# A change to a kernel

A Trainium2 kernel in raw Bass. Each change is traced through the code before it is run; then its result is given, and at the end why.

## The inputs

From the reference program:

~~~python
D_MODEL = 1024
BATCH = 1
SEQ = 512
DEPTH = 2
DEC_BATCH = 8
DEC_SEQ = 1
PAST_LEN = 2048
PAGE_SIZE = 128
N_MIXERS = 2
N_GMLP = (DEPTH + 1) // 2
N_ATT = DEPTH // 2
CHUNK = 128
GMLP_WIDTH = 2 * D_MODEL
GMLP_GROUPS = 8
GMLP_GROUP_DIM = GMLP_WIDTH // GMLP_GROUPS
N_HEADS = 16
HEAD_DIM = D_MODEL // N_HEADS
N_KV_HEADS = 4
GROUP = N_HEADS // N_KV_HEADS
IDX_HEADS = 8
IDX_DIM = 64
TOPK_MAX = 256
Q_BLOCK = 128
ROPE_THETA = 10000.0
IDX_SCALE = (IDX_DIM ** -0.5) * (IDX_HEADS ** -0.5)
ATT_SIZES = (N_HEADS * HEAD_DIM, N_KV_HEADS * HEAD_DIM, N_KV_HEADS * HEAD_DIM,
             IDX_HEADS * IDX_DIM, IDX_DIM, IDX_HEADS)
ATT_PROJ = sum(ATT_SIZES)
PEER_HEADS = 8
N_KEYS = 128
N_EXPERTS = N_KEYS * N_KEYS
PEER_TOPK = 16
PEER_KEY_DIM = 256
PEER_HALF = PEER_KEY_DIM // 2
PEER_BLOCK = 128
EPS = 1e-6
kernel_name = "gmlp_dsa_peer_hybrid_step"
~~~

The reference program's inputs, by name, type and shape:

~~~text
x_prompt: float32 [1, 512, 1024]
x_sample: float32 [8, 1, 1024]
cache_k: float32 [1, 160, 128, 4, 64]
cache_v: float32 [1, 160, 128, 4, 64]
cache_idx_k: float32 [1, 160, 128, 64]
page_table: int32 [8, 16]
norm_mix_g: float32 [2, 1024]
norm_ffn_g: float32 [2, 1024]
gmlp_w_in: float32 [1, 1024, 4096]
gmlp_v_g: float32 [1, 2048]
gmlp_w_s: float32 [1, 8, 128, 128]
gmlp_b_s: float32 [1, 8, 128]
gmlp_w_out: float32 [1, 2048, 1024]
att_w_in: float32 [1, 1024, 2120]
att_q_norm_g: float32 [1, 64]
att_k_norm_g: float32 [1, 64]
att_idx_k_norm_g: float32 [1, 64]
att_w_out: float32 [1, 1024, 1024]
peer_w_q: float32 [2, 1024, 2048]
peer_sub_k1: float32 [2, 128, 128]
peer_sub_k2: float32 [2, 128, 128]
peer_u: float32 [2, 16384, 1024]
peer_v: float32 [2, 16384, 1024]
~~~

## The kernel

This version passes the check below. Parts that the changes do not touch are left out, as marked.

~~~python
import math
from contextlib import ExitStack
import numpy as np
import concourse.bass as bass
from concourse import mybir
F32 = mybir.dt.float32
F32R = mybir.dt.float32r
BF16 = mybir.dt.bfloat16
U32 = mybir.dt.uint32
I32 = mybir.dt.int32
ALU = mybir.AluOpType
ACT = mybir.ActivationFunctionType
AX = mybir.AxisListType.X
P = 128
D = 1024
KC = D // P
TP, TS = 512, 8
T = TP + TS
HT = T // 2
# ... lines 20 to 25 left out
NHEAD, NKV, HD, IH = 16, 4, 64, 8
# ... lines 27 to 40 left out
RB = 4
GRP = 8
LOW = -3.0e38
PHASES = [("v_in", VT), ("u_in", VT), ("w_out", VT), ("q0", HTN), ("s0", NK), ("y0", NK),
          ("att", 20), ("ao", 8), ("q1", HTN), ("s1", NK), ("y1", NK)]
BASE = {}
N_SLABS = 0
for _name, _n in PHASES:
    BASE[_name] = N_SLABS
# ... lines 50 to 58 left out
class Count:
    def __init__(self):
        self.at = 0
    def up(self, by=1):
# ... lines 63 to 70 stand in the diff
SK = PAST + 1
UNIT = 4
NU = PAGES // UNIT
UK = UNIT * P
IDX_SCALE = (HD ** -0.5) * (IH ** -0.5)
KEEP_P, KEEP_S = 128, 256
LANES = P // TS
ITEMS = 4 * NHEAD
DIGITS = 32 // 4 + 3
# ... lines 80 to 86 stand in the diff
VSTAGES = 2 * VSTEPS
def build(nc, a, outs, layers=2):
    LAST_L = layers - 1
    stop_slab = N_SLABS if layers == 2 else BASE["att"]
    es = ExitStack()
    with es:
        def sem(name):
            return es.enter_context(nc.semaphore(name))
        START = 16512
        def at(name, shape, dt, offset):
            assert offset + int(np.prod(shape[1:])) * mybir.dt.size(dt) <= 212800, (name, offset)
            return nc.alloc_sbuf_tensor_at(name, shape, dt, offset=START + offset)
# ... lines 99 to 136 left out
        take = region()
# ... lines 138 to 156 left out
        take = region()
# ... lines 158 to 197 left out
        rows = [take(f"rows{r}", [P, D]) for r in range(RB)]
# ... lines 199 to 211 left out
        take = region()
        abuf, gbuf = [None] * 2, [None] * 2
        abuf[0], gbuf[0] = take("abuf0", [P, GRP, ND]), take("gbuf0", [P, NG, GRP, TG])
        assert take.end <= sc_at
        y_hi = [take("y_hi0", [P, GRP, ND], F32R), h_hi]
        y_lo = [take("y_lo0", [P, GRP, ND], F32R), h_lo]
        v_out = take("v_out", [P, D])
        assert take.end <= y_tail
        take = region(gates_at)
        abuf[1], gbuf[1] = take("abuf1", [P, GRP, ND]), take("gbuf1", [P, NG, GRP, TG])
        assert take.end <= gates_end
        take = region()
        kiT = take("kiT", [P, T])
        wiT = take("wiT", [P, T])
        qi_at = take.end
# ... lines 227 to 232 stand in the diff
        nmx = take("nmx", [P, 64])
        psums = take("psums", [P, 64])
        rinv = take("rinv", [P, 64])
        m8 = take("m8", [P, 3, 8])
        qiM = take("qiM", [P, TS * (HD + 8)])
        assert take.end >= sq_at + 4 * KC * T
        t_at = take.end
# ... lines 240 to 249 left out
        after_tiles = take.end
# ... lines 251 to 257 left out
        pT_s = again_take("pT_s", [P, PAGES, P])
        take = region(max(after_tiles, again_take.end))
# ... lines 260 to 286 left out
        vquad = [take(f"vquad{r}", [P, 4, VPAGES, 2 * P]) for r in range(VSLOTS)]
        tableB = take("tableB", [P, TS * PAGES], I32)
        rstdA = take("rstdA", [P, T])
# ... lines 290 to 300 left out
        acc = es.enter_context(nc.psum_tensor("acc", [P, 2, 2, 512], F32))
# ... lines 302 to 306 left out
        raw_loaded = [sem(f"raw_loaded{r}") for r in range(4)]
        hi_done, lo_done, slab_done = sem("hi_done"), sem("lo_done"), sem("slab_done")
        acc_free_dve, acc_free_act = sem("acc_free_dve"), sem("acc_free_act")
# ... lines 310 to 338 left out
        first_loaded = sem("first_loaded")
        stored = sem("stored")
        att_loaded, sqh_done, traw_done = sem("att_loaded"), sem("sqh_done"), sem("traw_done")
# ... lines 342 to 347 stand in the diff
        prep_done, prep_taken = sem("prep_done"), sem("prep_taken")
        idx_done, relu_done, idx_added = sem("idx_done"), sem("relu_done"), sem("idx_added")
        unit_loaded = [sem(f"unit_loaded{r}") for r in range(4)]
        unit_used = sem("unit_used")
        vquad_loaded = [sem(f"vquad_loaded{r}") for r in range(VSLOTS)]
        vquad_gathered = [sem(f"vquad_gathered{r}") for r in range(VSLOTS)]
        vquad_used, pageP_done = sem("vquad_used"), sem("pageP_done")
# ... lines 355 to 361 left out
        digit_done = sem("digit_done")
        s_max_done, s_exp_done, s_prob_done = sem("s_max_done"), sem("s_exp_done"), sem("s_prob_done")
        s_ptr_done, s_pT_done = sem("s_ptr_done"), sem("s_pT_done")
# ... lines 365 to 372 stand in the diff
        STEPS_OF = [((b + 1) * P - max(b * P, D0)) // HG for b in range(NDB)]
        STEP0 = [sum(STEPS_OF[:b]) for b in range(NDB)]
        ROUTE_SLABS = [20, 16, 16, 16]
# ... lines 376 to 392 left out
        def _(sp):
            def load(n, r):
                sp.dma_start(raw[r][:], a["slabs"][n].rearrange("p (c m) -> p c m", c=KC)).then_inc(
                    raw_loaded[r], 16)
            sp.dma_start(x[:, 0:4], a["xT"][:, 0:4]).then_inc(x_first, 16)
            sp.dma_start(x[:, 4:8], a["xT"][:, 4:8]).then_inc(x_loaded, 16)
            for r in range(4):
                load(r, r)
            sp.dma_start(ident[:], a["ident"]).then_inc(loaded, 16)
            sp.dma_start(iota[:], a["iota"]).then_inc(loaded, 16)
            sp.dma_start(vgain[:], a["vgain"].partition_broadcast(P)).then_inc(loaded, 16)
            sp.dma_start(mbias[:].rearrange("p g t -> p (g t)"), a["mbias"].partition_broadcast(P)).then_inc(loaded, 16)
            sp.dma_start(wsT[:], a["wsT"]).then_inc(loaded, 16)
            sp.dma_start(wdiag[:], a["wdiag"]).then_inc(loaded, 16)
            sp.dma_start(subk[:, 0:2, :], a["subk"][:, 0:2, :]).then_inc(subk_loaded, 16)
            sp.dma_start(subk[:, 2:4, :], a["subk"][:, 2:4, :]).then_inc(subk_loaded, 16)
            sp.dma_start(wcaus[:], a["wcaus"]).then_inc(loaded, 16)
            sp.dma_start(weye[:], a["weye"]).then_inc(loaded, 16)
            sp.dma_start(sel_t[:], a["sel_t"]).then_inc(loaded, 16)
            sp.dma_start(sel_p[:], a["sel_p"]).then_inc(loaded, 16)
            def next_load(q, r):
                sp.wait_ge(slab_done, q * 4 + (r - 3))
                load(q * 4 + r, r)
# ... lines 416 to 419 left out
            def peer_loads(l, last):
                q0 = BASE[f"s{l}"] // 4
                H0 = l * 2 * NG
                done = [0]
                def step(q, r):
                    next_load(q + (q0 + 1), r)
                    n = q * 4 + r
                    sp.wait_ge(acc_free_act, n + (l * NK + 3))
                    sp.dma_start(act_d[l][n], gelu[:, r % 2, :]).then_inc(act_stored[r % 2], 16)
# ... lines 429 to 433 left out
                def store_gates(chunk, cpar, taken):
                    sp.wait_ge(gate_taken, taken)
                    sp.dma_start(gate_d[l][chunk], gout[cpar][:]).then_inc(gate_stored[cpar], 16)
                for b in range(NDB):
                    steps(ROUTE_SLABS[b])
                    if b == 0:
                        sp.wait_ge(route_done, l * NDB + 1)
                        sp.dma_start(route_d[l], route[0:D0]).then_inc(route_stored, 16)
                        sp.wait_ge(route_stored, 16 * (l + 1))
# ... lines 443 to 457 left out
            def page(b, u, j):
                at_page = b * PAGES + u * UNIT + j
                return sp.value_load(tableB[0:1, at_page:at_page + 1], min_val=0, max_val=NPOOL - 1)
            loads(4, BASE["s0"] + 4)
            def load_unit(k):
                u, b = divmod(k, TS)
                pages = [page(b, u, j) for j in range(UNIT)]
                sp.wait_ge(unit_used, k + 1)
                for j in range(UNIT):
                    sp.dma_start(unit[k % 4][:, j, :], a["ck"][bass.ds(pages[j], 1)].squeeze(0)).then_inc(
                        unit_loaded[k % 4], 16)
            def load_index_keys(u):
                for b in range(SP_SAMPLES):
                    for j in range(UNIT):
                        value = page(b, u, j)
                        sp.dma_start(ik[:, u, b, j, :], a["cki"][bass.ds(value, 1)].squeeze(0)).then_inc(ik_loaded[u], 16)
            def load_values(s):
                half, step = divmod(s, VSTEPS)
                if s >= VSLOTS:
                    sp.wait_ge(vquad_used, s - VSLOTS + 1)
                for b in range(4):
                    value = page(4 * half + b, 0, step * VPAGES)
                    sp.dma_start(vquad[s % VSLOTS][:, b, 0, :], a["cv"][bass.ds(value, 1)].squeeze(0)).then_inc(
                        vquad_loaded[s % VSLOTS], 16)
# ... lines 482 to 493 stand in the diff
                sp.wait_ge(ik_used, STEPS + 1)
                for s in range(VSLOTS):
                    load_values(s)
                sp.wait_ge(unit_used, 4 + STEPS)
                for r in range(2, 4):
                    next_load(BASE["ao"] // 4, r)
                for s in range(VSLOTS, VSTAGES):
                    load_values(s)
                loads(BASE["ao"] + 4, BASE["s1"] + 4)
                peer_loads(1, N_SLABS)
        @block.tensor
        def _(pe):
            def slab(n, r, par, m_hi, m_lo, start=True, stop=True, free=None, made=None):
                pe.wait_ge(hi_done, n + 1)
                pe.wait_ge(lo_done, n + 1)
# ... lines 509 to 519 left out
                last.then_inc(slab_done, 1)
            def dense(n, r, par, m_hi, m_lo, free, made=None):
                pe.wait_ge(hi_done, n + 1)
                pe.wait_ge(lo_done, n + 1)
# ... lines 524 to 529 left out
                last.then_inc(slab_done, 1)
# ... lines 531 to 550 left out
            def v_steps(n, first):
                for r in range(4):
# ... lines 553 to 557 left out
                    if not (first and r == 0):
                        m = n + r - 1
                        pe.wait_ge(acc_free_dve, m + 3)
# ... lines 561 to 566 left out
            pe.wait_ge(acc_free_dve, VT + 2)
# ... lines 568 to 609 left out
            def peer(l):
                base = BASE[f"s{l}"]
# ... lines 612 to 616 left out
                def s_only(count):
                    end = done[0] + count
# ... lines 619 to 640 left out
                pe.wait_ge(acc_free_dve, DVE_TILES[f"q{l}"] + HTN + 2)
# ... lines 642 to 699 left out
                base = BASE[f"y{l}"]
# ... lines 701 to 713 left out
            def attention():
                base = BASE["att"]
                norm_at = [0]
                n_rot = [0]
                D0 = DVE_TILES["att"]
                def after(s):
                    kind, j = TILES[s]
                    par = s % 2
                    if kind not in ROPED:
                        return
                    pe.wait_ge(traw_done, n_rot[0] + 1)
                    if kind in NORMED:
                        pe.wait_ge(sqh_done, norm_at[0] + 1)
                        pe.wait_ge(hs_taken, norm_at[0])
                        for half in range(2):
                            last = pe.matmul(misc[:, half, 0:HT], headones[:], sqh[par][:, half * HT:(half + 1) * HT],
                                             start=True, stop=True)
                        last.then_inc(hs_done, 1)
                        norm_at[0] += 1
                    for half in range(2):
                        last = pe.matmul(acc[:, par, half, 0:HT], rot[:], traw[par][:, half * HT:(half + 1) * HT],
# ... lines 735 to 741 stand in the diff
                        sums(2)
# ... lines 743 to 750 stand in the diff
                pe.matmul(misc[0:HD, 3, 0:TS], sel8[:], wiT[0:IH, TP:T], start=True, stop=True).then_inc(prep_done, 1)
                pe.wait_ge(qi_ready, 1)
                def index_of(i):
                    b, h = 1 + i // IH, i % IH
# ... lines 755 to 757 left out
                    pe.matmul(acc[:, 0, i % 2, 0:(b + 1) * P], qiT[p0:p0 + HD, h // 2, b * P:(b + 1) * P],
                              kiT[p0:p0 + HD, 0:(b + 1) * P], start=True, stop=True).then_inc(idx_done, 1)
                for k in range(STEPS):
                    u, b = divmod(k, TS)
                    if k % 2 == 0 and k < 3 * IH:
# ... lines 763 to 769 left out
                    for half in range(2):
                        rows = slice(half * HD, (half + 1) * HD)
                        last = pe.matmul((acc[0:HD, 1, u % 2, 0:UK // 2] if half == 0 else misc[0:HD, u % 2, 0:UK // 2]
# ... lines 773 to 776 left out
                pe.wait_ge(s_relu_done, 2 * (NU - 1))
# ... lines 778 to 782 left out
                for u in range(NU + 1):
                    n = UK if u < NU else 1
                    pe.wait_ge(s_relu_done, 2 * NU + 1)
# ... lines 786 to 790 left out
                pe.wait_ge(s_score_taken, NU + 1)
# ... lines 792 to 805 left out
                pe.wait_ge(s_log_taken, NU - 1)
# ... lines 807 to 811 left out
                pe.wait_ge(s_log_taken, NU + 1)
                pe.wait_ge(relu_done, 3 * IH)
                for j in range(2):
                    for b, (t0, w) in enumerate(BLOCK):
                        bank = misc[0:w, 2 + j, b * P:(b + 1) * P] if b < 4 else acc[0:w, 0, 0, j * P:(j + 1) * P]
                        last = pe.transpose(bank, vA[:, j, t0:t0 + w], ident[:])
# ... lines 818 to 820 left out
                for k in range(NU):
                    if k >= 2:
                        pe.wait_ge(s_pT_done, k - 1)
                    for j in range(UNIT):
                        g = k * UNIT + j
                        last = pe.transpose(misc[:, 2 + k % 2, j * P:(j + 1) * P], logits[:, g * P:(g + 1) * P], ident[:])
# ... lines 827 to 845 stand in the diff
                            last.then_inc(s_pv_done, 1)
                def log_of(i):
                    b, h = divmod(i, NHEAD)
                    p0 = (h % 2) * HD
                    pe.matmul(log_bank[i % 3][:, 0:(b + 1) * P], qA[p0:p0 + HD, h // 2, b * P:(b + 1) * P],
                              kT2[p0:p0 + HD, h // 4, 0:(b + 1) * P], start=True, stop=True).then_inc(log_done, 1)
                def turn(i):
# ... lines 853 to 858 left out
                    for k in range(b + 1):
                        last = pe.transpose(acc[:, 1, i % 2, k * P:(k + 1) * P], prob[i % 5][:, k * P:(k + 1) * P],
# ... lines 861 to 871 left out
                def block_output(b):
                    pe.wait_ge(o_done, NHEAD * (b + 1))
                    pe.wait_ge(pT_done, min(NHEAD * (b + 1) + 1, ITEMS))
                    for k in range(8):
                        last = pe.transpose(acc[:, 1, k // 4, (k % 4) * P:(k % 4 + 1) * P], o_tok[:, k * P:(k + 1) * P],
# ... lines 877 to 879 left out
                pe.wait_ge(s_pT_done, NU + 1)
                for i in range(ITEMS + 5):
                    if i >= NHEAD + 4 and (i - 4) % NHEAD == 0:
                        block_output((i - 4) // NHEAD - 1)
                    if i % 2 == 0 and i < ITEMS:
                        if i >= 2:
                            pe.wait_ge(log_taken, i - 1)
                        log_of(i)
                        log_of(i + 1)
                    if 3 <= i < ITEMS + 3:
# ... lines 890 to 897 stand in the diff
                last.then_inc(oS_turned, 1)
                pe.wait_ge(oT_lo, 8)
                pe.wait_ge(oS_done, 2)
            linear("q0", 1)
            pe.wait_ge(h_lo_done, KC)
            peer(0)
            if layers == 2:
                attention()
                linear("ao")
# ... lines 907 to 910 left out
        def _(act):
            step = Count()
            for par in range(2):
                act.sem_inc(act_stored[par], 16)
                act.sem_inc(gate_stored[par], 16)
            def split(q, r, first=False):
                act.wait_ge(raw_loaded[r], q * 16 + 16)
                if not first:
                    act.wait_ge(slab_done, q * 4 + (r - 3))
                act.activation(w_hi[r][:], raw[r][:], ACT.Copy).then_inc(hi_done, 1)
            def ahead(q, r, last=False, first=False):
                if not last:
                    split(q + 1 if r >= 2 else q, (r + 2) % 4, first)
            def square(k, c):
                act.activation(sq[:, c, :], x[:, c, :], ACT.Square).then_inc(sq_done, 1)
            def gained(k, c):
                act.activation((h_hi if k in (0, 2) else xg_hi)[:, c, :], x[:, c, :], ACT.Copy,
                               scale=gains[:, k, c:c + 1]).then_inc(xg_hi_done, 1)
            def root(k):
                act.wait_ge(sumsq_done, k + 1)
                act.activation(rms[:].rearrange("p (h t) -> p h t", h=2), misc[:, 0:2, 0:HT], ACT.Sqrt, bias=eps,
                               scale=1.0 / D).then_inc(rms_done, 1)
# ... lines 933 to 992 left out
            for f in range(VT):
                if f == 0:
                    act.wait_ge(vnorm_done, NB)
                    act.dma_start(outs["chunk_v"], vtok[0:TS, 4, :]).then_inc(vout, 16)
                    act.wait_ge(slab_done, BASE["w_out"])
                act.wait_ge(g_done, f + 1)
                act.activation(g_hi[:, f, :], u[:, f, :], ACT.Copy).then_inc(g_hi_done, 1)
            def plain(phase, last=False):
                q0 = BASE[phase] // 4
# ... lines 1002 to 1005 left out
            for s in range(16):
                ahead(BASE["w_out"] // 4 + s // 4, s % 4)
                if s % 2 and s >= 3:
                    c = (s - 3) // 2
                    act.wait_ge(acc_free_dve, DVE_TILES["w_out"] + c + 3)
                    gained(1, c)
                    square(1, c)
            act.wait_ge(acc_free_dve, DVE_TILES["w_out"] + KC + 2)
# ... lines 1014 to 1016 left out
            def peer(l):
                q0 = BASE[f"s{l}"] // 4
# ... lines 1019 to 1021 left out
                def s_step(q, r):
# ... lines 1023 to 1025 left out
                    act.wait_ge(slab_done, n + (B0 + 1))
                    act.wait_ge(act_stored[par], (q * 2 + (l * NK // 2 + r // 2 + 1)) * 16)
                    act.activation(gelu[:, par, :], acc[:, 0, par, 0:ND], ACT.Gelu_apprx_tanh).then_inc(acc_free_act, 1)
# ... lines 1029 to 1123 left out
                for j in range(J):
# ... lines 1125 to 1128 left out
                    for c in range(GRP):
                        n = j * GRP + c
                        ahead(yq0 + n // 4, n % 4, last=l == LAST_L and n >= NK - 2)
                        if j + 1 < J:
                            if c == 0:
                                act.wait_ge(slab_done, j * GRP + BASE[f"y{l}"])
                            hi_part(j + 1, c, 1 - par)
                        if l < LAST_L and n >= NK - 4:
                            act.wait_ge(acc_free_dve, DVE_TILES[f"y{l}"] + n - 2 + 3)
# ... lines 1138 to 1141 left out
            def attention():
                base = BASE["att"]
                q0 = base // 4
                n_norm = [0]
                def after(s):
                    if TILES[s][0] in NORMED:
                        act.wait_ge(hs_taken, n_norm[0] + 1)
                        if n_norm[0] >= 2:
                            act.wait_ge(rrms_used, n_norm[0] - 1)
                        act.activation(rms_h[n_norm[0] % 2][:], ms_h[:], ACT.Sqrt, bias=eps).then_inc(rms_h_done, 1)
                        n_norm[0] += 1
# ... lines 1153 to 1162 left out
                def load_index_keys(s):
                    u, b = s // 4, SP_SAMPLES + s % 4
                    if b < TS:
                        for j in range(UNIT):
# ... lines 1167 to 1187 stand in the diff
                def take_index(u):
                    if u < NU:
                        n = UK
                        keys = relu_s[:, u * UK:u * UK + n].rearrange("p (j h x) -> p j h x", j=UNIT, h=2)
                        act.activation(keys[:, :, 0], acc[0:HD, 1, u % 2, 0:UK // 2].rearrange(
                            "p (j x) -> p j x", j=UNIT), ACT.Relu).then_inc(s_relu_done, 1)
                        act.activation(keys[:, :, 1], misc[0:HD, u % 2, 0:UK // 2].rearrange(
                            "p (j x) -> p j x", j=UNIT), ACT.Relu).then_inc(s_relu_done, 1)
                    else:
                        act.activation(relu_s[:, PAST:SK], acc[0:HD, 1, 0, 0:1], ACT.Relu).then_inc(s_relu_done, 1)
# ... lines 1198 to 1204 stand in the diff
                        n = (2 + k // IH) * P
                        act.wait_ge(idx_done, k + 1)
                        if k >= 2:
                            act.wait_ge(idx_added, k - 1)
                        act.activation(relu[k % 2][:, 0:n], acc[:, 0, k % 2, 0:n], ACT.Relu).then_inc(relu_done, 1)
# ... lines 1210 to 1212 left out
                act.wait_ge(ik_used, STEPS + 1)
                take_index(NU)
                for u in range(NU + 1):
# ... lines 1216 to 1221 stand in the diff
                        take_logits(k // TS, UK)
                    if k % 2 == 0 and 2 <= k and k + 3 < STEPS:
                        load_unit(k + 3)
                act.wait_ge(s_new_done, 1)
                take_logits(NU, 1)
# ... lines 1227 to 1230 left out
                act.activation(v_tok[0:TS, 4, :], acc[0:TS, 0, 0, 0:2 * P], ACT.Copy).then_inc(prep_taken, 1)
                act.wait_ge(s_max_done, 1)
                act.activation(logits[:], logits[:], ACT.Exp, bias=smx[:, 1:2], scale=HD ** -0.5,
                               accum_out=smx[:, 2:3]).then_inc(s_exp_done, 1)
                for k in range(NU + 1):
                    act.wait_ge(s_ptr_done, k + 1)
                    if k < NU:
                        act.activation(pT_s[:, 4 * k:4 * k + 4, :], misc[:, 2 + k % 2, :].rearrange(
# ... lines 1239 to 1241 left out
                def exp_of(i):
# ... lines 1243 to 1245 left out
                    act.activation(prob[i % 5][:, 0:n], prob[i % 5][:, 0:n], ACT.Exp, bias=nmx[:, i:i + 1],
                                   scale=-1.0, accum_out=psums[:, i:i + 1]).then_inc(exp_done, 1)
# ... lines 1248 to 1254 left out
                for i in range(ITEMS + 5):
                    if i >= NHEAD + 4 and (i - 4) % NHEAD == 0:
                        b = (i - 4) // NHEAD - 1
                        for k in range(2):
                            act.wait_ge(oT_done, 2 * b + k + 1)
                            act.activation(h_hi[:, 4 * k:4 * k + 4, b * P:(b + 1) * P],
                                           acc[:, 1, k, :].rearrange("p (k t) -> p k t", t=P), ACT.Copy).then_inc(
# ... lines 1262 to 1283 left out
                for s in range(8):
                    ahead(BASE["ao"] // 4 + s // 4, s % 4)
                    if s >= 2:
                        act.wait_ge(acc_free_dve, DVE_TILES["ao"] + s - 2 + 3)
                        gained(3, s - 2)
                        square(3, s - 2)
                for c in range(6, KC):
                    act.wait_ge(acc_free_dve, DVE_TILES["ao"] + c + 3)
# ... lines 1292 to 1294 left out
            if layers == 2:
                act.wait_ge(acc_free_dve, DVE_TILES["att"] - 2 + 3)
                square(2, 6)
                act.wait_ge(acc_free_dve, DVE_TILES["att"] + 2)
# ... lines 1299 to 1305 left out
        def _(dve):
            step = Count()
            dve.sem_inc(acc_free_dve, 2)
            dve.sem_inc(acc_free_act, 2)
            dve.sem_inc(gate_taken, 2)
            dve.sem_inc(unit_used, 4)
# ... lines 1312 to 1327 left out
            def halves(t):
                return t.rearrange("p (h t) -> p h t", h=2)
# ... lines 1330 to 1348 left out
            def v_steps(n, first):
                for r in range(4):
                    dve.wait_ge(slab_done, n + r + 1)
                    if not first or r >= 2:
                        dve.wait_ge(vtr_done, n + r - 1)
                    dve.tensor_tensor(halves(vT[:, r % 2, :]), acc[:, r % 2, :, 0:HT], halves(rstd[:]),
                                      ALU.mult).then_inc(acc_free_dve, 1)
# ... lines 1356 to 1358 left out
            def take_u(f):
                n = BASE["u_in"] + f
                dve.wait_ge(slab_done, n + 1)
                dve.tensor_tensor(halves(u[:, f, :]), acc[:, n % 2, :, 0:HT], halves(rstd[:]),
                                  ALU.mult).then_inc(acc_free_dve, 1)
                dve.wait_ge(acc_free_dve, DVE_TILES["u_in"] + f + 3)
# ... lines 1365 to 1399 left out
            for m in range(8):
                dve.wait_ge(slab_done, BASE["w_out"] + 2 * m + 2)
                dve.tensor_tensor(halves(x[:, m, :]), halves(x[:, m, :]), acc[:, m % 2, :, 0:HT], ALU.add).then_inc(
                    acc_free_dve, 1)
                dve.wait_ge(acc_free_dve, DVE_TILES["w_out"] + m + 3)
# ... lines 1405 to 1410 left out
            def q_tiles(l):
                k = 2 * l + 1
                root(k, rstd[:])
                for n in range(HTN):
                    dve.wait_ge(slab_done, BASE[f"q{l}"] + n + 1)
                    dve.tensor_tensor(halves(qT[:, n, :]), acc[:, n % 2, :, 0:HT], halves(rstd[:]),
                                      ALU.mult).then_inc(acc_free_dve, 1)
# ... lines 1418 to 1439 left out
            def chosen(w, heads, values, scratch, kv, ki, kf, sums, sums2, tv, tp, td, rw, rwf, place, pick, out,
# ... lines 1441 to 1443 left out
                dve.tensor_copy(kf[0:w].rearrange("p (s h) k -> p s h k", s=2),
                                ki[0:w].rearrange("p (h s) k -> p s h k", s=2)).then_inc(dve_step, step.up())
# ... lines 1446 to 1568 left out
            def peer(l):
# ... lines 1570 to 1575 left out
                dve.wait_ge(acc_free_dve, DVE_TILES[f"q{l}"] + HTN + 2)
# ... lines 1577 to 1624 left out
                def weight_low(n):
                    r = n % 4
                    dve.wait_ge(hi_done, n + 1)
                    dve.wait_ge(lo_done, n)
# ... lines 1629 to 1639 left out
                for n in range(NK):
# ... lines 1641 to 1652 left out
                    dve.wait_ge(slab_done, BASE[f"y{l}"] + n + 1)
                    dve.wait_ge(acc_free_dve, DVE_TILES[f"y{l}"] + n + 2 - GRP + 1)
                    dve.tensor_tensor(x[:, c, D0:TP], x[:, c, D0:TP], acc[:, 0, c % 2, 0:ND],
                                      ALU.add).then_inc(acc_free_dve, 1)
                    if l < LAST_L and n >= NK - 3:
                        dve.wait_ge(acc_free_dve, DVE_TILES[f"y{l}"] + n + 3)
# ... lines 1659 to 1661 left out
            def attention():
                base = BASE["att"]
# ... lines 1664 to 1671 left out
                dve.sem_inc(sel_ready, 1)
                root(2, rstdA[:])
                dve.tensor_tensor(rstd2[:], rstdA[:], rstdA[:], ALU.mult).then_inc(dve_step, step.up())
                dve.wait_ge(dve_step, step.at)
                dve.wait_ge(att_loaded, 16 * N_ATT)
                def after(s):
                    kind, j = TILES[s]
                    par = s % 2
                    if kind not in ROPED:
                        return
                    if kind in NORMED:
                        dve.wait_ge(hs_done, n_norm[0] + 1)
                        dve.scalar_tensor_tensor(halves(ms_h[:]), misc[:, 0:2, 0:HT], 1.0 / HD, halves(rstd2[:]),
                                                 ALU.mult, ALU.mult).then_inc(hs_taken, 1)
                    n = n_rot[0]
                    dve.wait_ge(rot_done, n + 1)
                    dve.tensor_tensor(halves(rb[:]), acc[:, par, :, 0:HT], halves(sinT[:]), ALU.mult).then_inc(
                        acc_free_dve, 1)
                    dve.wait_ge(acc_free_dve, DVE_TILES["att"] + s + 3)
                    dve.wait_ge(ra_done, n + 1)
                    if kind in NORMED:
                        dve.tensor_tensor(ra[n % 2][:], ra[n % 2][:], rb[:], ALU.add).then_inc(ra_used, 1)
                        dve.wait_ge(rms_h_done, n_norm[0] + 1)
                        r = rms_h[n_norm[0] % 2]
                        dve.reciprocal(r[:], r[:]).then_inc(rrms_done, 1)
                        n_norm[0] += 1
                    else:
                        dve.tensor_tensor(dest[kind](j), ra[n % 2][:], rb[:], ALU.add).then_inc(ra_used, 1)
                        dve.wait_ge(ra_used, n + 1)
# ... lines 1701 to 1711 stand in the diff
                                                 ALU.mult, ALU.mult).then_inc(traw_done, 1)
                        dve.wait_ge(traw_done, n_traw[0] + 1)
                        n_traw[0] += 1
                    elif kind in ROPED:
                        dve.tensor_tensor(halves(traw[par][:]), src, halves(rstdA[:]), ALU.mult).then_inc(traw_done, 1)
                        dve.wait_ge(traw_done, n_traw[0] + 1)
                        n_traw[0] += 1
                    if s:
                        after(s - 1)
                    if kind not in ROPED:
                        dve.tensor_tensor(halves(dest[kind](j)), src, halves(rstdA[:]), ALU.mult).then_inc(
# ... lines 1723 to 1730 stand in the diff
                qi_rows = diag(qiM[:], HD + 8)
                for half in range(2):
                    for odd in range(2):
                        dve.tensor_copy(qi_rows[half * HD:(half + 1) * HD, :, odd:8:2],
                                        qiT[odd * HD:(odd + 1) * HD, :, TP:T].rearrange("d i b -> d b i")).then_inc(
                            dve_step, step.up())
                dve.wait_ge(dve_step, step.at)
                dve.sem_inc(qi_ready, 1)
                dve.wait_ge(prep_done, 1)
                dve.tensor_scalar(wi_tok[:].rearrange("p b h -> p (b h)"), misc[:, 2, 0:4 * IH], IDX_SCALE, None,
# ... lines 1741 to 1746 left out
                dve.sem_inc(prep_taken, 1)
                dve.wait_ge(qM_clear, 1)
                for h in range(NHEAD):
                    p, kk, odd = h // 8, h // 4 % 2, h % 2
                    dve.tensor_copy(diag(qM[:, p, :], P + 16)[kk * HD:(kk + 1) * HD, :, h],
                                    qA[odd * HD:(odd + 1) * HD, h // 2, TP:T]).then_inc(dve_step, step.up())
                for p in range(2):
                    for kk in range(2):
                        dve.tensor_copy(knew[kk * HD:(kk + 1) * HD, p, :],
                                        kT2[kk * HD:(kk + 1) * HD, 2 * p + kk, TP:T]).then_inc(dve_step, step.up())
                dve.wait_ge(dve_step, step.at)
                dve.sem_inc(qM_ready, 1)
# ... lines 1759 to 1775 left out
                def search():
# ... lines 1777 to 1779 left out
                    dve.wait_ge(s_score_taken, NU + 1)
# ... lines 1781 to 1820 left out
                dve.wait_ge(idx_added, 3 * IH)
# ... lines 1822 to 1829 left out
                dve.wait_ge(s_log_taken, NU + 1)
# ... lines 1831 to 1844 left out
                def biased(i):
# ... lines 1846 to 1850 left out
                    dve.tensor_tensor_reduce(out=prob[i % 5][:, 0:n], in0=log_bank[i % 3][:, 0:n], in1=idxs[:, b, 0:n],
                                             scale=-(HD ** -0.5), scalar=-LOW, op0=ALU.add, op1=ALU.min,
# ... lines 1853 to 1880 left out
                for m in range(8):
                    dve.wait_ge(slab_done, BASE["ao"] + m + 1)
                    dve.tensor_tensor(halves(x[:, m, :]), halves(x[:, m, :]), acc[:, m % 2, :, 0:HT], ALU.add).then_inc(
                        acc_free_dve, 1)
                    dve.wait_ge(acc_free_dve, DVE_TILES["ao"] + m + 3)
# ... lines 1886 to 1893 left out
            if layers == 2:
                dve.wait_ge(acc_free_dve, DVE_TILES["att"] + 2)
# ... lines 1896 to 1898 left out
        def _(pool):
            def split(q, r):
                pool.wait_ge(hi_done, q * 4 + (r + 1))
                pool.tensor_tensor(w_lo[r][:], raw[r][:], w_hi[r][:].bitcast(F32), ALU.subtract).then_inc(
                    lo_done, 1)
            def ahead(q, r, last=False):
                if not last:
                    split(q + 1 if r >= 2 else q, (r + 2) % 4)
# ... lines 1907 to 1916 left out
            def peer(l):
                q0 = BASE[f"s{l}"] // 4
# ... lines 1919 to 1939 left out
                for n in range(2 * NK):
                    if n < NK or n >= 2 * NK - 2:
                        if n >= NK and l < LAST_L:
                            pool.wait_ge(lo_done, BASE[f"y{l}"] + n - NK + 2)
                        ahead(q0 + n // 4, n % 4, last=l == LAST_L and n >= 2 * NK - 2)
# ... lines 1945 to 1950 left out
            if layers == 2:
                pool.wait_ge(acc_free_dve, DVE_TILES["att"] + 2)
# ... lines 1953 to 1960 left out
                def scale(s):
                    if s in normed:
                        n, m = normed[s]
                        kind, j = TILES[s]
                        pool.wait_ge(ra_used, n + 1)
# ... lines 1966 to 1974 stand in the diff
                        n = n_ra[0]
                        pool.wait_ge(traw_done, n + 1)
                        if n >= 2:
                            pool.wait_ge(ra_used, n - 1)
                        pool.tensor_tensor(ra[n % 2][:], traw[s % 2][:], cosT[:], ALU.mult).then_inc(ra_done, 1)
                        if kind in NORMED:
# ... lines 1981 to 1990 stand in the diff
                    half, step = divmod(s, VSTEPS)
                    if s >= VSLOTS:
                        pool.wait_ge(vquad_used, s - VSLOTS + 1)
                    for b in range(4):
                        k = (4 * half + b) * PAGES + step * VPAGES + 1
                        pool.indirect_dma_start(out=vquad[s % VSLOTS][:, b, 1, :], out_offset=None,
                                                in_=a["cv"].rearrange("n p f -> (n p) f"),
                                                in_offset=bass.IndirectOffsetOnAxis(ap=pageP[:, k:k + 1], axis=0)).then_inc(
                            vquad_gathered[s % VSLOTS], 16)
                plain(BASE["ao"] // 4, 2)
# ... lines 2001 to 2003 left out
            pool.wait_ge(acc_free_dve, DVE_TILES[f"y{LAST_L}"] + NK + 2)
# ... lines 2005 to 2007 left out
def _slabs(w):
    n = w.shape[1] // P
    return w.reshape(KC, P, n, P).transpose(2, 1, 0, 3).reshape(n, P, D)
# ... lines 2011 to 2019 stand in the diff
    inv = np.exp(f(-math.log(10000.0)) * np.arange(half, dtype=f) / f(half)).astype(f)
    pos = np.concatenate([np.arange(TP), np.full(TS, PAST)]).astype(f)
    ang = (pos[None, :] * inv[:, None]).astype(f)
    swap = np.zeros((P, P), f)
# ... lines 2024 to 2026 left out
def layout(i, layers=2):
    w_in = np.asarray(i["gmlp_w_in"])[0]
    f = np.float32
    slabs = [_slabs(w_in[:, WIDTH:]), _slabs(w_in[:, :WIDTH]),
             np.asarray(i["gmlp_w_out"])[0].reshape(2, KC, P, 8, P).transpose(3, 0, 2, 1, 4).reshape(16, P, D)]
    for l in range(layers):
        if l == 1:
            slabs += att_slabs(i)
        slabs.append(_slabs(np.asarray(i["peer_w_q"])[l]))
        slabs.append(np.asarray(i["peer_u"])[l].reshape(P, NK, KC, P).transpose(1, 3, 2, 0).reshape(NK, P, D))
        slabs.append(np.asarray(i["peer_v"])[l].reshape(P, NK // GRP, GRP, KC, P).transpose(1, 3, 0, 2, 4).reshape(
            NK, P, D))
    xs = np.concatenate([np.asarray(i["x_prompt"])[0], np.asarray(i["x_sample"])[:, 0]], 0)
    ws = np.asarray(i["gmlp_w_s"])[0]
    keys = np.stack([np.asarray(i[n])[l].T for l in range(2) for n in ("peer_sub_k1", "peer_sub_k2")], 1)
# ... lines 2042 to 2093 left out
def kernel(**inputs):
# ... lines 2095 to 2106 left out
    ki = r["kiT_out"].T
    return (y[None, :TP], y[TP:, None], k[None, None, :TP], v[None, None, :TP], ki[None, None, :TP],
            k[None, TP:, None], v[None, TP:, None], ki[None, TP:, None], r["chunk_v_out"][None, :, None])
~~~

## The check

Each version is built for the chip and then run in the instruction-level simulator with its race detector on. The run must end, and the outputs must be finite and agree with the reference within bounds. A version can fail by a data race, a semaphore race, a deadlock, NaN or inf, wrong values, a read of memory that it has not written, or a refusal by the build. The simulator fills memory that was never written with NaN and refuses most reads of bytes that still belong to an earlier tile.

## Change 1, to the kernel above

~~~diff
--- before.py
+++ after.py
@@ -63,8 +63,10 @@
         self.at = self.at + by
         return by
 OUTS = {"yT": (P, KC, T), "chunk_v": (TS, WIDTH), "kT": (HD, NKV, T), "vT": (P, 2, T), "kiT": (HD, T)}
-TILES = [("ki", 0), ("wi", 0)] + [("qi", j) for j in range(4)] + [("k", j) for j in range(NKV)] + [
+TILES = [("ki", 0)] + [("qi", j) for j in range(4)] + [("k", j) for j in range(NKV // 2)] + [
     ("q", j) for j in range(8)] + [("v", j) for j in range(2)]
+NT = 17
+ATT_SLABS = 20
 NORMED = {"ki": 2, "k": 1, "q": 0}
 ROPED = {"ki", "k", "q", "qi"}
 PAST, PAGES, NPOOL = 2048, 16, 160
@@ -80,7 +82,7 @@
 STEPS = NU * TS
 OUT = -1.0e30
 SP_SAMPLES = 5
-DIGIT_AFTER = [min(3 * k + 2, STEPS - 1) for k in range(DIGITS)]
+DIGIT_AFTER = [min(3 * k + 5, STEPS - 1) for k in range(DIGITS)]
 ROUNDS_FIRST = KEEP_P // 8 - DIGITS
 VSLOTS, VPAGES = 3, 2
 VSTEPS = PAGES // VPAGES
@@ -227,6 +229,7 @@
         qiT = take("qiT", [P, 4, T])
         kT2 = take("kT2", [P, NKV, T])
         vA = take("vA", [P, 2, T])
+        k_two = at("k_two", [P, 2, T], F32, take.end)
         v_tok = take("v_tok", [P, NB, 2 * P])
         qA = take("qA", [P, 8, T])
         wi_tok = take("wi_tok", [P, 4, IH])
@@ -342,6 +345,7 @@
         hs_done, hs_taken, rot_done = sem("hs_done"), sem("hs_taken"), sem("rot_done")
         rms_h_done, rope_done = sem("rms_h_done"), sem("rope_done")
         qM_ready, sel_ready = sem("qM_ready"), sem("sel_ready")
+        keys_twice = sem("keys_twice")
         qi_ready, qM_clear, ik_used = sem("qi_ready"), sem("qM_clear"), sem("ik_used")
         ik_loaded = [sem(f"ik_loaded{u}") for u in range(NU)]
         ik_loaded_act = [sem(f"ik_loaded_act{u}") for u in range(NU)]
@@ -365,8 +369,8 @@
         s_pv_done, oS_done = sem("s_pv_done"), sem("oS_done")
         kv_out = sem("kv_out")
         vout = sem("vout")
-        dest = {"ki": lambda j: kiT[:], "wi": lambda j: wiT[:], "qi": lambda j: qiT[:, j, :],
-                "k": lambda j: kT2[:, j, :], "v": lambda j: vA[:, j, :], "q": lambda j: qA[:, j, :]}
+        dest = {"ki": lambda j: kiT[:], "qi": lambda j: qiT[:, j, :],
+                "k": lambda j: k_two[:, j, :], "v": lambda j: vA[:, j, :], "q": lambda j: qA[:, j, :]}
         oS_tok_done, oS_turned = sem("oS_tok_done"), sem("oS_turned")
         ra_done, ra_used, rrms_done, rrms_used = sem("ra_done"), sem("ra_used"), sem("rrms_done"), sem("rrms_used")
         block = es.enter_context(nc.Block())
@@ -482,12 +486,17 @@
             peer_loads(0, min(stop_slab, BASE["att"] + 4))
             if layers == 2:
                 sp.wait_ge(att_loaded, 16 * N_ATT)
-                for u in range(NU):
+                for u in range(NU - 1):
                     loads(BASE["att"] + 4 + 4 * u, BASE["att"] + 8 + 4 * u)
                     load_index_keys(u)
+                next_load(BASE["att"] // 4 + 4, 0)
+                for r in range(NT % 4, 4):
+                    sp.wait_ge(raw_loaded[r], BASE["ao"] // 4 * 16 - 16)
+                    sp.sem_inc(raw_loaded[r], 16)
+                load_index_keys(NU - 1)
                 for r in range(2):
                     next_load(BASE["ao"] // 4, r)
-                sp.wait_ge(slab_done, BASE["att"] + 20)
+                sp.wait_ge(slab_done, BASE["att"] + NT)
                 for k in range(STEPS):
                     if k < 4 or k % 2 == 0:
                         load_unit(k)
@@ -735,7 +744,7 @@
                                          start=True, stop=True)
                     last.then_inc(rot_done, 1)
                     n_rot[0] += 1
-                for s in range(20):
+                for s in range(NT):
                     slab(base + s, s % 4, s % 2, hh, hl, free=(acc_free_dve, D0 + s + 1),
                          made=normed(2) if s == 0 else None)
                     if s == 0:
@@ -743,8 +752,11 @@
                         pe.wait_ge(att_loaded, 16 * N_ATT)
                     else:
                         after(s - 1)
-                after(19)
-                pe.wait_ge(rope_done, 20)
+                after(NT - 1)
+                pe.wait_ge(slab_done, base + NT)
+                pe.sem_inc(slab_done, ATT_SLABS - NT)
+                pe.wait_ge(rope_done, NT + 1)
+                pe.wait_ge(keys_twice, 144)
                 pe.wait_ge(sel_ready, 1)
                 for b in range(4):
                     pe.transpose(misc[:, 2, b * IH:(b + 1) * IH], wiT[0:IH, b * P:(b + 1) * P], ident[0:IH, 0:IH])
@@ -827,19 +839,21 @@
                     last.then_inc(s_ptr_done, 1)
                 pe.wait_ge(s_pT_done, NU - 1)
                 pe.transpose(misc[0:TS, 2, 0:P], pnew[:], ident[:]).then_inc(s_ptr_done, 1)
-                def s_values(s):
+                def s_values(s, j):
                     half, step = divmod(s, VSTEPS)
                     slot = s % VSLOTS
                     out = [misc[b * 32:b * 32 + 32, 2, half * 2 * P:(half + 1) * 2 * P] for b in range(4)]
                     rows = [slice((4 * half + b) // 2 * 32, (4 * half + b) // 2 * 32 + 32) for b in range(4)]
-                    pe.wait_ge(vquad_loaded[slot], 16 * 4 * (s // VSLOTS + 1))
-                    pe.wait_ge(vquad_gathered[slot], 16 * 4 * (s // VSLOTS + 1))
-                    for j in range(VPAGES):
-                        for b in range(4):
-                            last = pe.matmul(out[b], pT_s[:, step * VPAGES + j, rows[b]], vquad[slot][:, b, j, :],
-                                             start=step == 0 and j == 0, stop=False)
-                    last.then_inc(vquad_used, 1)
-                    if step == VSTEPS - 1:
+                    if j == 0:
+                        pe.wait_ge(vquad_loaded[slot], 16 * 4 * (s // VSLOTS + 1))
+                    else:
+                        pe.wait_ge(vquad_gathered[slot], 16 * 4 * (s // VSLOTS + 1))
+                    for b in range(4):
+                        last = pe.matmul(out[b], pT_s[:, step * VPAGES + j, rows[b]], vquad[slot][:, b, j, :],
+                                         start=step == 0 and j == 0, stop=False)
+                    if j == VPAGES - 1:
+                        last.then_inc(vquad_used, 1)
+                    if step == VSTEPS - 1 and j == VPAGES - 1:
                         for b in range(4):
                             last = pe.matmul(out[b], pnewT[:, rows[b]], v_tok[0:TS, 4, :], start=False, stop=True)
                         if half:
@@ -890,8 +904,8 @@
                         turn(i - 3)
                     if 4 <= i < ITEMS + 4:
                         pv(i - 4)
-                    if i % 4 == 3 and i < ITEMS:
-                        s_values(i // 4)
+                    if i % 2 == 1 and i < ITEMS:
+                        s_values(i // 4, i // 2 % 2)
                 pe.wait_ge(oS_tok_done, 1)
                 for c in range(4):
                     last = pe.transpose(misc[:, 3, c * P:(c + 1) * P], oS_tok[:, c * P:(c + 1) * P], ident[:])
@@ -1167,21 +1181,23 @@
                             value = page(b, u, j)
                             act.dma_start(ik[:, u, b, j, :], a["cki"][bass.ds(value, 1)].squeeze(0)).then_inc(
                                 ik_loaded_act[u], 16)
-                for s in range(20):
-                    ahead(q0 + s // 4, s % 4)
+                for s in range(NT):
+                    if s + 2 < NT:
+                        ahead(q0 + s // 4, s % 4)
                     if s == 0:
                         root(2)
                         act.wait_ge(att_loaded, 16 * N_ATT)
-                    if 3 <= s < 3 + 4 * NU:
-                        load_index_keys(s - 3)
+                    if 1 <= s < 1 + 4 * NU:
+                        load_index_keys(s - 1)
                     if TILES[s][0] in NORMED:
                         act.wait_ge(traw_done, sum(k in ROPED for k, _ in TILES[:s]) + 1)
                         act.activation(sqh[s % 2][:].rearrange("p (h t) -> p h t", h=2), acc[:, s % 2, :, 0:HT],
                                        ACT.Square).then_inc(sqh_done, 1)
                     if s:
                         after(s - 1)
-                after(19)
-                act.wait_ge(rope_done, 20)
+                after(NT - 1)
+                act.wait_ge(rope_done, NT + 1)
+                act.wait_ge(keys_twice, 144)
                 act.dma_start(outs["kT"], kT2[0:HD]).then_inc(kv_out, 16)
                 act.dma_start(outs["vT"], vA[:]).then_inc(kv_out, 16)
                 act.dma_start(outs["kiT"], kiT[0:HD]).then_inc(kv_out, 16)
@@ -1198,7 +1214,7 @@
                 def take_logits(u, n):
                     act.activation(logits[:, u * UK:u * UK + n], misc[:, 2 + (u % 2), 0:n], ACT.Copy).then_inc(
                         s_log_taken, 1)
-                act.wait_ge(slab_done, base + 20)
+                act.wait_ge(slab_done, base + NT)
                 act.dma_start(behind[:], a["behind"].partition_broadcast(P)).then_inc(behind_loaded, 16)
                 for k in range(STEPS):
                     if k < 3 * IH:
@@ -1216,6 +1232,9 @@
                     n = UK if u < NU else 1
                     act.wait_ge(s_score_done, u + 1)
                     act.activation(score[:, u * UK:u * UK + n], misc[:, u % 2, 0:n], ACT.Copy).then_inc(s_score_taken, 1)
+                act.sem_inc(hi_done, ATT_SLABS - NT)
+                for r in range(2):
+                    split(BASE["ao"] // 4, r)
                 for k in range(STEPS):
                     if k % TS == TS - 1:
                         act.wait_ge(unit_used, 4 + k + 1)
@@ -1701,11 +1720,15 @@
                         dve.sem_inc(rope_done, 1)
                     dve.wait_ge(ra_used, n + 1)
                     n_rot[0] += 1
-                for s in range(20):
+                for s in range(NT):
                     kind, j = TILES[s]
                     par = s % 2
                     dve.wait_ge(slab_done, base + s + 1)
                     src = acc[:, par, :, 0:HT]
+                    if kind == "ki":
+                        dve.tensor_tensor(halves(wiT[0:IH]), acc[HD:HD + IH, par, :, 0:HT], halves(rstdA[HD:HD + IH]),
+                                          ALU.mult).then_inc(rope_done, 1)
+                        dve.wait_ge(rope_done, 1)
                     if kind in NORMED:
                         g = NORMED[kind]
                         dve.scalar_tensor_tensor(halves(traw[par][:]), src, again[:, g:g + 1], halves(rstdA[:]),
@@ -1723,8 +1746,10 @@
                             acc_free_dve, 1)
                         dve.wait_ge(acc_free_dve, DVE_TILES["att"] + s + 3)
                         dve.sem_inc(rope_done, 1)
-                after(19)
-                dve.wait_ge(rope_done, 20)
+                after(NT - 1)
+                dve.sem_inc(acc_free_dve, ATT_SLABS - NT)
+                dve.wait_ge(rope_done, NT + 1)
+                dve.wait_ge(keys_twice, 144)
                 dve.tensor_scalar(pageP[:], tableB[:], float(P), rowno[:, 0:1], ALU.mult, ALU.add).then_inc(pageP_done, 1)
                 def diag(t, width):
                     return t.rearrange("p (b w) -> p b w", w=width)
@@ -1966,9 +1991,17 @@
                         pool.wait_ge(rrms_done, m + 1)
                         pool.tensor_tensor(dest[kind](j), ra[n % 2][:], rms_h[m % 2][:], ALU.mult).then_inc(rrms_used, 1)
                         pool.wait_ge(rrms_used, m + 1)
+                        if kind == "ki":
+                            pool.dma_start(kiT[HD:P], kiT[0:HD]).then_inc(keys_twice, 16)
+                        if kind == "k":
+                            for rows in (slice(0, HD), slice(HD, P)):
+                                for h in range(2):
+                                    pool.dma_start(kT2[rows, 2 * j + h, :], k_two[h * HD:(h + 1) * HD, j, :]).then_inc(
+                                        keys_twice, 16)
                         pool.sem_inc(rope_done, 1)
-                for s in range(20):
-                    ahead(BASE["att"] // 4 + s // 4, s % 4)
+                for s in range(NT):
+                    if s + 2 < NT:
+                        ahead(BASE["att"] // 4 + s // 4, s % 4)
                     scale(s - 2)
                     kind, j = TILES[s]
                     if kind in ROPED:
@@ -1981,10 +2014,13 @@
                             normed[s] = n, n_rms[0]
                             n_rms[0] += 1
                         n_ra[0] += 1
-                scale(18)
-                scale(19)
-                pool.wait_ge(rope_done, 20)
+                scale(NT - 2)
+                scale(NT - 1)
+                pool.wait_ge(rope_done, NT + 1)
                 pool.memset(qM[:], 0.0).then_inc(qM_clear, 1)
+                pool.sem_inc(lo_done, ATT_SLABS - NT)
+                for r in range(2):
+                    split(BASE["ao"] // 4, r)
                 pool.wait_ge(pageP_done, 1)
                 pool.wait_ge(ik_used, STEPS + 1)
                 for s in range(VSTAGES):
@@ -2011,9 +2047,9 @@
 def att_slabs(i):
     w = np.asarray(i["att_w_in"])[0]
     q, k, v, qi, ki, wi = np.split(w, np.cumsum([NHEAD * HD, NKV * HD, NKV * HD, IH * HD, HD]), axis=1)
-    twice = np.concatenate([k[:, j // 2 * HD:(j // 2 + 1) * HD] for j in range(2 * NKV)], 1)
-    pad = np.concatenate([wi, np.zeros((D, P - IH), np.float32)], 1)
-    return [_slabs(np.concatenate([ki, ki, pad, qi, twice, q, v], 1)), _slabs(np.asarray(i["att_w_out"])[0])]
+    pad = np.zeros((D, P - HD - IH), np.float32)
+    unused = np.zeros((D, (ATT_SLABS - NT) * P), np.float32)
+    return [_slabs(np.concatenate([ki, wi, pad, qi, k, q, v, unused], 1)), _slabs(np.asarray(i["att_w_out"])[0])]
 def rotary():
     f = np.float32
     half = HD // 2
~~~

### Trace

1. Hunks in order.
- TILES drops `wi` and two `k` tiles; `NT = 17`, `ATT_SLABS = 20`.
- `DIGIT_AFTER` moves from 3k+2 to 3k+5.
- `k_two` [P,2,T] is placed at `take.end` after `vA`, over `v_tok`.
- New semaphore `keys_twice`; `dest["k"]` becomes `k_two`.
- SP loads 17 slabs, adds 16 to `raw_loaded[1..3]`, and waits `slab_done` att+17.
- PE loops NT, adds 3 to `slab_done`, waits `rope_done` 18 and `keys_twice` 144.
- `s_values` is split by page j and called at every odd i.
- ACT loops NT, issues its index-key loads from s=1, adds 3 to `hi_done` and splits ao slabs 0 and 1 after the score loop.
- DVE extracts `wiT` from rows 64..71 of the ki tile and adds 3 to `acc_free_dve`.
- Pool duplicates keys by DMA, adds 3 to `lo_done` and splits ao 0 and 1.
- `att_slabs` is repacked.

2. Slab columns. ki 64 + wi 8 + pad 56 = 128, one slab. qi gives 512 = 4, k gives 256 = 2, q gives 1024 = 8, v gives 256 = 2: 17 in all, in the order of TILES. `unused` adds 3, so the phase table's 20 holds.

3. Does the wi extraction read PSUM before the rotation overwrites it? At s=0 DVE waits `slab_done`, reads `acc[HD:HD+IH, 0]`, waits its own `rope_done` 1, then makes `traw`. PE's rot matmul into that acc waits `traw_done` 1, and ACT's Square waits it too. Both inputs start at partition 64, one in PSUM and one in SBUF. The output is `wiT[0:IH]`, exactly the rows PE reads later. No other `rope_done` increment can precede that wait, since Pool's for ki needs `traw_done`.

4. Do the wi rows disturb ki? `headones` and `rot` already serve two 64-row heads in each q tile, so rows 64..127 stay apart. They yield finite values that the DMA `kiT[HD:P]` <- `kiT[0:HD]` replaces. That DMA is issued after `pool.wait_ge(rrms_used, m + 1)`, so its source has landed.

5. `rope_done` total: wi 1, four qi by DVE, eleven normed tiles by Pool (ki, 2 k, 8 q), two v by DVE: 18 = NT+1. `keys_twice`: one ki DMA plus 2 tiles × 4 = 9 DMAs × 16 = 144. It is waited only at the full count, which the Trainium skill's DMA engine page says is the value meaning all data landed. PE, ACT and DVE all wait it before reading kT2 or kiT. Pool does not, yet next it only clears qM.

6. Key placement: `kT2[rows, 2j+h]` <- `k_two[h*HD.., j]` for both row halves. Tile j=1 fills heads 2 and 3 twice each, as `twice` did.

7. Is the `k_two` overlay safe? It takes 2·520·4 = 4160 bytes; `v_tok` takes 5·256·4 = 5120, so it stays inside. The printed `v_tok` write (ACT, row block 4) lies after ACT's 144 wait. The others are left out, but PE's transposes that feed them come after PE's own 144 wait. If `sq` underlies those bytes, its reads ended before `rms` and therefore before any `traw`.

8. SP counts. The loop u=0..2 loads att+4..att+15; `next_load(att//4 + 4, 0)` loads att+16. Slots 1..3 then hold (att+16)/4 loads, i.e. `BASE["ao"]//4*16 - 16`, which SP waits for before adding 16. The next wait on them, `q*16+16` with q = ao/4, needs the true ao load. `next_load(ao//4, 1)` waits slab_done att+18, supplied by PE's +3, which depends on no later SP work.

9. Other counters. PE waits `slab_done` base+17 before adding 3. DVE has waited tile 16's `acc_free_dve` before adding 3. ACT adds 3 to `hi_done` after `rope_done` 18, when every slab has been consumed; Pool does likewise for `lo_done`. Splits: `s + 2 < NT` means the last is s=14, slab 16. Then ao 0 and 1 are split explicitly, and the later `ahead(ao, 0)` takes ao+2. The sequence has neither gap nor repeat. DVE_TILES is left out; a value built from the 20-slab table fits.

10. Could Pool's moved split deadlock? It waits `hi_done` ao+1, which ACT gives after the score loop. That loop needs PE scores, which need ACT's ReLUs, and these need DVE's `idx_added`, which comes behind DVE's `qM_clear` wait; `qM_clear` is incremented before Pool blocks. Pool's gathers follow, and PE needs those first at i=3. No cycle closes.

11. Tile pipeline with ki followed directly by qi. Every s from 0 to 14 is roped, so n = s. At s=2 Pool runs `scale(0)` to its `rrms_used` wait before rewriting `ra[0]`. DVE rewrites `traw[0]` at s=2 after `after(0)` waited `rot_done` and `ra_done`. Slab 2 needs acc_free D0+3, given by `after(0)` in DVE's s=1 trip.

12. ACT's earlier index loads: at s=1 it has passed `traw_done` 1, so slab 0, `root` and layer 0's reads are finished. Where `ik` lies is left out. What has moved ahead is only slab 1's matmuls and `after(0)`, whose buffers recur through all tiles and so can hardly share with `ik`. The calls s=1..16 give indices 0..15.

13. `s_values`: i=1 gives (0,0), i=3 (0,1), i=5 (1,0), i=63 (15,1), so 16 stages. j=0 reads only the page that `vquad_loaded` covers, j=1 only the gathered one. `vquad_used` comes on the last j=1 matmul; the tensor engine page of the Trainium skill says matmuls complete in program order, so both pages are free by then. `start` stays on step 0, j 0, in the old order; half 1 opens at i=33, after half 0's closing matmuls at i=31. The PSUM page says such a start clears bits over the bank and quadrants, not data, so half 0's sums survive. `s_pT_done` NU+1 precedes the loop.

14. Units: SP and ACT now wait att+17. Slots 2 and 3 last held slabs 14 and 15, which PE has consumed by then.

15. `DIGIT_AFTER` has 11 entries: 5, 8, ..., 29, then 32 and 35 both clamp to 31. Before, the last two were 29 and 31, all distinct. Code that looks a step up once would lose a digit; a comparison per digit would not. The lines that use it are left out, so this remains a doubt, not a finding.

16. Weighing: every printed count, overlay and order closes. The riskiest new access is the DMA copy of `k_two` and `kiT` into key rows that PE reads, closed by `pe.wait_ge(keys_twice, 144)`. The residue is the doubled last entry of `DIGIT_AFTER` and the unseen place of `ik`. The forecast is a pass.

Verdict before the run: it passes the check (chance of passing: 77 in 100).

### Result

The version passed the check. It also gave the right result on a Trainium2 chip.

## Why change 1 passed

A near version failed with a data race:

~~~text
RaceCondition: Single-core race (core 0)
WRITE(raw1_54) without proper synchronization with prior op WRITE(raw1_54) that updates raw_loaded1 to 1360, but this WRITE only waited on raw_loaded1 >= 1344. Both are SDMA packets (numbered per (queue, engine) ring, over the whole run, in the order their producers registered them): prior is packets on HWDGE queue of SP (qSPDynamicHW) engines 0,1,2,3,4,5,6,7,8,9,10,11,12,13,14,15 (#590 on engine 0); current is packets on HWDGE queue of SP (qSPDynamicHW) engines 0,1,2,3,4,5,6,7,8,9,10,11,12,13,14,15 (#614 on engine 0): same ring (engine 0), but no packet from #590 up to (not including) #614 ca [cut]
[cut]
~~~

From that version to this one:

~~~diff
--- before.py
+++ after.py
@@ -487,12 +487,15 @@
             if layers == 2:
                 sp.wait_ge(att_loaded, 16 * N_ATT)
-                for u in range(NU):
+                for u in range(NU - 1):
                     loads(BASE["att"] + 4 + 4 * u, BASE["att"] + 8 + 4 * u)
                     load_index_keys(u)
+                next_load(BASE["att"] // 4 + 4, 0)
+                for r in range(NT % 4, 4):
+                    sp.wait_ge(raw_loaded[r], BASE["ao"] // 4 * 16 - 16)
+                    sp.sem_inc(raw_loaded[r], 16)
+                load_index_keys(NU - 1)
                 for r in range(2):
                     next_load(BASE["ao"] // 4, r)
                 sp.wait_ge(slab_done, BASE["att"] + NT)
-                for r in range(2, 4):
-                    sp.wait_ge(raw_loaded[r], BASE["ao"] // 4 * 16)
                 for k in range(STEPS):
                     if k < 4 or k % 2 == 0:
~~~

The easiest place to break was the three ring positions that 17 slabs leave empty. PE closes the gap with `pe.sem_inc(slab_done, ATT_SLABS - NT)`, so for those three counts `slab_done` does not mean that someone consumed a load.

The near version still loaded all 20 slabs. Slab att+17 went into `raw[1]` and raised `raw_loaded1` to 1360, but no split ever waited for it. `next_load(BASE["ao"] // 4, 1)` waits only for `slab_done` att+18, which the bare increment grants. The message names that pair: two writes of `raw1_54`, with only 1344 awaited. The near version's own `raw_loaded` waits covered slots 2 and 3 alone, and stood after the ao load.

Here `BASE["ao"]` is 340, so 340 // 4 * 16 = 1360. SP loads only att+16 in the last group. For slots 1 to 3 it runs `sp.wait_ge(raw_loaded[r], BASE["ao"] // 4 * 16 - 16)`, that is 1344, and then adds 16 itself. No unread load stands before the ao load, and the count still reaches 1360.

The rule comes from the message and from the Trainium skill's DMA page: DMAs on one queue are not ordered, and only the full semaphore count shows that data has landed.

The trace in hindsight. Step 8 decided it: the slots hold (320+16)/4 = 84 loads, 1344, awaited before SP adds 16. It checks this as a count and does not say that an unread load would race; step 16 names the `keys_twice` copy as riskiest instead.



Steps 7 (`sq`, other `v_tok` writes), 9 (DVE_TILES), 12 (`ik`), 14 (what the units overlay) and 15 (the digit code) rested on left-out lines. The pass settles them for the simulator: no race was reported and the doubled 31 in `DIGIT_AFTER` costs no digit that the check can see. The separate chip run gave right values.

To carry over. When a change skips the consumers of some ring slots and makes up their counters by hand, check that no load into those slots is left without a wait on its own completion count before the next load overwrites it.
